# A change to a kernel

A Trainium2 kernel in raw Bass. Each change is traced through the code before it is run; then its result is given, and at the end why.

## The inputs

From the reference program:

~~~python
D_MODEL = 1024
BATCH = 1
SEQ = 256
DEPTH = 1
N_META = 16
CHUNK = 128
PAD = CHUNK - N_META
CONF_WIDTH = D_MODEL
CONF_KERNEL = 31
SSM_INNER = 2 * D_MODEL
SSM_HEAD_DIM = 64
SSM_HEADS = SSM_INNER // SSM_HEAD_DIM
SSM_GROUPS = 4
SSM_STATE = 128
SSM_CONV = 7
XBC_WIDTH = SSM_INNER + 2 * SSM_GROUPS * SSM_STATE
N_BRANCHES = 2
N_EXPERTS = 16
CAPACITY_FACTOR = 2
EXPERT_FF = 2 * D_MODEL
OFF_CONF = 0
OFF_Z = OFF_CONF + 2 * CONF_WIDTH
OFF_XBC = OFF_Z + SSM_INNER
OFF_DT = OFF_XBC + XBC_WIDTH
OFF_GATE = OFF_DT + 2 * SSM_HEADS
IN_WIDTH = OFF_GATE + N_BRANCHES * D_MODEL
EPS = 1e-6
GLA_HEADS = 4
GLA_DK = 64
GLA_DV = 128
GLA_GATE_RANK = 16
GLA_GATE_TEMP = 16.0
GLA_CHUNK = 64
SWA_HEADS = 8
SWA_KV_HEADS = 2
SWA_HEAD_DIM = 64
SWA_WINDOW = 128
SWA_BLOCK = 128
PEER_HEADS = 8
PEER_N_KEYS = 128
PEER_N_EXPERTS = PEER_N_KEYS * PEER_N_KEYS
PEER_QUERY_DIM = 256
PEER_TOPK = 16
PEER_TOKEN_BLOCK = 128
RMS_EPS = 1e-6
GLA_QK_WIDTH = GLA_HEADS * GLA_DK
def setup_inputs(seed=0):
    out = dict(first_inputs(seed))
    for name, value in second_inputs(seed + 1).items():
        if name != "x":
            out[name + "_2"] = value
    return out
def setup_inputs(seed=0):
    import zlib
    import numpy as np
    out = dict(_drawn_inputs(seed))
    spreads = {}
    factors = {'b_conf_dw': 3.736,
     'conf_ln_g': 6.147,
     'conf_ln_b': 6.094,
     'b_ssm_conv': 3.054,
     'ssm_d': 6.537,
     'w_ssm_norm': 4.605,
     'w_norm_ffn': 3.852,
     'norm1_g_2': 7.273,
     'norm2_g_2': 64.0,
     'b_gla_alpha_2': 8.0,
     'gla_norm_g_2': 24.645,
     'swa_sinks_2': 40.28,
     'swa_norm_g_2': 64.0,
     'final_g_2': 8.111}
    for name, (base, spread) in spreads.items():
        noise = np.random.default_rng([zlib.crc32(name.encode()), seed]).standard_normal(out[name].shape)
        drawn = base * np.exp(spread * noise) if base else spread * noise
        out[name] = __import__('jax').numpy.asarray(drawn.astype(out[name].dtype))
    for name, factor in factors.items():
        out[name] = (out[name] * factor).astype(out[name].dtype)
    return out
~~~

## The kernel

This version passes the check below. Parts that the changes do not touch are left out, as marked.

~~~python
from contextlib import ExitStack
import concourse.bass as bass
from concourse import mybir
P = 128
F32 = mybir.dt.float32
F32R = mybir.dt.float32r
U32 = mybir.dt.uint32
ACT = mybir.ActivationFunctionType
ALU = mybir.AluOpType
AX_X = mybir.AxisListType.X
D = 1024
KT = D // P
SEQ = 256
META = 16
T = META + SEQ
TT = ((0, 128), (128, 128), (256, T - 256))
EPS = 1e-6
CONF_TAPS = 31
CONF_PAD = CONF_TAPS // 2
# ... lines 20 to 24 left out
GROUPS = 4
# ... lines 26 to 32 left out
EXPERTS = 16
CAP = 2 * T // EXPERTS
FF = 2 * D
FT = FF // P
FIRST = 1
RING = 4
SLOT = 4096
# ... lines 40 to 50 left out
        self.sem, self.n = sem, 0
# ... lines 52 to 55 left out
    def link(self, eng, ins):
        self.step(ins)
        eng.wait_ge(self.sem, self.n)
# ... lines 59 to 64 left out
        self.freed = {}
# ... lines 66 to 75 left out
    def load(self, sp, i):
        if i >= RING:
            sp.wait_ge(*self.freed[i - RING])
        self.fetch(sp, i)
# ... lines 80 to 94 left out
    neg, exp, w_out, log_out = (s.sem(f"{name}_{k}") for k in ("neg", "exp", "w", "log"))
# ... lines 96 to 120 left out
SCANS = (FWD, BWD)
SCAN_COLS = [sum(n for _, n, _ in scan) for scan in SCANS]
DECAYS = 3
SCAN_ALL = sum(SCAN_COLS)
# ... lines 125 to 127 left out
ADA_AT = 288
# ... lines 129 to 164 left out
def mixer(nc, s):
    w, ps = s.t1, s.ps
    tiles, ada = plan_mixer(s)
    pos = {(kind, m): t for t, (kind, m, _, _) in enumerate(tiles)}
# ... lines 169 to 191 left out
        w.freed[unit] = (ada_done, k + 1)
# ... lines 193 to 213 left out
    with nc.Block() as block:
        @block.gpsimd
        def _(pool):
# ... lines 217 to 225 left out
            pool.affine_select(out=s.since[:, :, :], in_=s.since[:, :, :], compare_op=ALU.is_ge, fill=0.0,
                               base=0, pattern=[[P, len(TT)], [-1, T]], channel_multiplier=1).then_inc(masks, 1)
# ... lines 228 to 235 left out
        def _(sp):
# ... lines 237 to 240 left out
            before = {tiles[pos["ssm", m]][2]: m + 1 for m in range(1, 3)}
            for i in range(len(w.units)):
                w.load(sp, i)
                if i == ada[-1] + RING:
                    sp.wait_ge(ada_out, 1 + HALVES - 8)
                    for q in range(4):
                        sp.dma_start(s.mod48[q // 2:48:2, 64 * (q % 2):64 * (q % 2) + 64], s.modrow[32 * q:32 * q + 1, :, :])\
# ... lines 248 to 268 stand in the diff
            def convolve(padded, out, ms, taps, bias, n_taps, done):
                for j in range(n_taps):
                    for m in ms:
                        tap = taps[:, m * n_taps + j:m * n_taps + j + 1]
                        src = padded[:, m, j:j + T]
                        if j == 0:
                            ins = dve.tensor_scalar(out[:, m, :], src, tap, bias[:, m:m + 1], ALU.mult, ALU.add)
                        else:
                            dve.wait_ge(s.dve.sem, s.dve.n - (len(ms) - 1))
# ... lines 278 to 283 left out
                    if j == n_taps - 2:
                        dve.wait_ge(s.dve.sem, s.dve.n)
# ... lines 286 to 290 left out
            def conv_conf():
                for half in range(2):
# ... lines 293 to 296 left out
                    part = s.cpad[:, 4 * half:4 * half + 4, CONF_PAD:CONF_PAD + T]
# ... lines 298 to 459 left out
            for m in range(KT):
# ... lines 461 to 467 left out
                dve.tensor_tensor(s.u[:, m, :], s.u[:, m, :], s.gates[:, KT + m, :], ALU.add).then_inc(evac_d, 1)
# ... lines 469 to 482 left out
            link(dve.tensor_tensor(s.mod[:, :], ps[:, 3, 0:48], s.col("ada_b"), ALU.add))
            for m in range(KT):
                t = pos["out", m]
                dve.wait_ge(tiled, t + 1)
                dve.tensor_tensor(s.h[:, m, :], s.h[:, m, :], ps[:, t % 2, 0:T], ALU.add).then_inc(evac_d, 1)
                if m + 2 < KT:
                    lower_weights(parts_of[pos["out", m + 2]][0])
# ... lines 490 to 496 stand in the diff
                if t >= 2:
                    pe.wait_ge(*evac[t - 2])
                bank = ps[:, t % 2, :]
                if kind == "dt":
                    for j, (t0, n) in enumerate(TT):
                        for k in range(KT):
                            last = pe.matmul(bank[0:n, j * 64:j * 64 + 64], s.u[:, k, t0:t0 + n], wt[:, k, :],
                                             start=k == 0, stop=k == KT - 1)
                elif kind in ("sum", "var"):
                    pe.wait_ge(*((conf_done, KT) if kind == "sum" else (centred2, 1)))
                    src = s.conf if kind == "sum" else lngrid
                    for k in range(KT):
                        last = pe.matmul(bank[:, 0:T], s.ones[:, :], src[:, k, :], start=k == 0, stop=k == KT - 1)
                elif t not in parts_of:
                    for k in range(KT):
                        last = pe.matmul(bank[:, 0:T], wt[:, k, c:c + P], s.u[:, k, :], start=k == 0, stop=k == KT - 1)
                else:
                    hi, hi_sem, lo, lo_sem = {"conf": (s.conf_hi, c_hi, s.conf_lo, c_lo), "ssm": (s.y_hi, y_hi, s.y_lo, y_lo),
                                              "out": (s.m_hi, m_hi, s.u_lo, m_lo)}.get(kind, (s.u_hi_mid, u_hi, s.u_lo_mid, u_lo))
                    if t == mid[0]:
                        pe.wait_ge(u_lo, 1)
                    for n in parts_of[t]:
                        k0 = parts[n][1]
                        pe.wait_ge(w_hi, n + 1)
                        for src, sem in ((hi, hi_sem), (lo, lo_sem)):
                            for k in range(KT):
                                if m == 0 and t not in mid:
                                    pe.wait_ge(sem, k0 + k + 1)
# ... lines 525 to 530 stand in the diff
                                             start=False, stop=n == parts_of[t][-1] and k == KT - 1)
                last.then_inc(tiled, 1)
            def ada_products(k):
                wt = w.wait(pe, ada[k])
                at = 64 * k if k < 8 else ADA_AT
# ... lines 536 to 538 left out
                if k >= 8:
                    pe.wait_ge(y_out, k - 7)
# ... lines 541 to 554 left out
            def turn_sums():
                pe.wait_ge(sums, 1)
                for j, (t0, n) in enumerate(TT):
                    last = pe.matmul(ps[0:n, 3, 64 * j:64 * j + 64], s.csT[:, t0:t0 + n], s.ident[0:64, 0:64],
                                     is_transpose=True, start=True, stop=True)
# ... lines 560 to 567 left out
            def turn_x(i):
                j, q = i // 4, i % 4
                t0, n = TT[j]
# ... lines 571 to 574 left out
                for r in range(4):
                    last = pe.matmul(ps[0:n, 5 + i % 3, P * r:P * r + P], s.xbc[:, 4 * q + r, t0:t0 + n], s.ident[:, :],
                                     is_transpose=True, start=True, stop=True)
                last.then_inc(xt, 1)
            def rows(h):
# ... lines 580 to 585 left out
            def scan_pair(p):
# ... lines 587 to 589 left out
                for d in range(2):
                    for j, (t0, n) in enumerate(TT):
                        c0, width, at = SCANS[d][j]
# ... lines 593 to 598 left out
            def sum_squares(ms):
                for m in ms:
                    pe.wait_ge(squared, m + 1)
                    pe.matmul(ps[:, 7, 0:T], s.ones[:, :], s.sq[:, m % 4, :], start=m == 0, stop=m == IT - 1,
                              skip_group_check=True).then_inc(y_sum, 1)
# ... lines 604 to 655 left out
            for m in range(KT):
                proj(pos["ssm", m])
                if m == 3:
                    pe.wait_ge(ada_sent, 16 * 4)
# ... lines 660 to 680 stand in the diff
            def round_weights(n):
                act.wait_ge(*w.ready[parts[n][0]])
# ... lines 683 to 685 left out
                act.activation(upper_part(n), weights_of(n), ACT.Copy).then_inc(w_hi, 1)
# ... lines 687 to 718 left out
            def decays(h):
# ... lines 720 to 722 left out
                for d in range(2):
                    for j, (t0, n) in enumerate(TT):
                        c0, width, at = SCANS[d][j]
# ... lines 726 to 822 left out
            act.activation(s.std[:, :], ps[:, 7, 0:T], ACT.Sqrt, bias=s.eps[:, 0:1], scale=1.0 / INNER).then_inc(ystd, 1)
# ... lines 824 to 827 left out
            for m in range(KT):
                for n in parts_of[pos["ssm", m]]:
                    round_weights(n + 2)
                act.wait_ge(evac_d, KT + m + 1)
                act.activation(s.m_hi[:, m, :], s.u[:, m, :], ACT.Copy).then_inc(m_hi, 1)
            for m in range(KT):
                if m + 2 < KT:
                    round_weights(parts_of[pos["out", m + 2]][0])
                act.wait_ge(evac_d, 2 * KT + m + 1)
                act.activation(s.conf[:, m, :], s.h[:, m, :], ACT.Square).then_inc(hsq, 1)
SLOTS = EXPERTS * CAP
HALF = 64
PAIR = HALF + CAP
# ... lines 841 to 855 stand in the diff
    def source(e, u):
        if u < 8:
            rows = (s.d["w_gate"], s.d["w_up"])[u % 2][e, 256 * (u // 2):256 * (u // 2) + 256, :]
# ... lines 859 to 891 stand in the diff
            sp.wait_ge(products, 8 * e + u + 1 + FIRST)
        else:
            sp.wait_ge(down, 4 * e + u - 8 + 1 + FIRST)
# ... lines 895 to 936 stand in the diff
                                last = pe.matmul(s.ps[HALF * j:HALF * j + CAP, 2 * c + u % 2, :],
                                                 s.tokens[:, 2 * (u // 2) + k, :],
# ... lines 939 to 944 stand in the diff
                        last = pe.matmul(s.ps[:, 4, PAIR * q:PAIR * q + PAIR],
                                         s.hidden[:, c, :].rearrange("t (p q) -> t q p", q=4)[:, q, :],
                                         s.ident[0:PAIR, 0:PAIR], is_transpose=True, start=True, stop=True)
                    last.then_inc(turned, 1)
                    pe.wait_ge(turned_out, 2 * e + c + 1)
                    for j in range(2):
                        wd = arrived(pe, e, 8 + 2 * c + j)
                        for q in range(4):
                            for half in range(2):
                                last = pe.matmul(s.ps[HALF * half:HALF * half + CAP, 5, :],
                                                 s.hidden_t[:, c, q, HALF * j:HALF * j + CAP],
                                                 wd[q // 2][:, 1024 * (q % 2) + 512 * half:1024 * (q % 2) + 512 * half + 512],
# ... lines 957 to 1058 stand in the diff
            link(dve.tensor_tensor(exp[:, :, :], ps[:, 7, EXPERTS:4 * EXPERTS].rearrange("p (j e) -> p j e", j=3),
                                   s.row3[:, 0:3].unsqueeze(2).to_broadcast([P, 3, EXPERTS]), ALU.mult))
# ... lines 1061 to 1116 stand in the diff
GLA_BLOCKS = SEQ // GLA_BLOCK
KEPT = [GLA_BLOCK * b * (b + 1) // 2 for b in range(GLA_BLOCKS + 1)]
LIMIT = 80.0
QT = SEQ // P
SWA_HEADS = 8
SWA_ORDER = (0, 4, 1, 5, 2, 6, 3, 7)
def second_mixer(nc, s):
    w, ps, u0, x, m1 = s.w, s.ps, s.in2_first, s.x, s.m1
# ... lines 1125 to 1133 left out
    (squared, gains, summed, var, root, rstd, spread, scaled, normed, x_done, tiled, evac, alpha,
# ... lines 1135 to 1137 left out
     sspread, scat, out, added, x_sq, sum2, root2, rstd2, spread2, scaled2, normed2) = (s.sem(f"mix2_{k}") for k in names)
# ... lines 1139 to 1144 left out
    pos = {(kind, i): t for t, (kind, i, _) in enumerate(tiles)}
    FIRST_TILES = 5
    w.freed[U_QK] = (tiled, FIRST_TILES)
    w.freed[U_MIX] = (tiled, pos["v_swa", 0] + 1)
    w.freed[U_QS] = (tiled, pos["q_swa", 3] + 1)
    w.freed[U_V] = (tiled, pos["v", 1] + 1)
    w.freed[U_R] = (tiled, pos["r", 3] + 1)
# ... lines 1152 to 1184 left out
            def proj(t):
                kind, i, bank = tiles[t]
                before = [q for q in range(t) if tiles[q][2] == bank]
                if before:
                    pe.wait_ge(evac, before[-1] + 1)
                unit = w.wait(pe, {"k_swa": U_MIX, "q_swa": U_QS, "v": U_V, "v_swa": U_MIX, "r": U_R}[kind])
                if kind == "v":
                    for k in range(KT):
                        last = pe.matmul(ps[:, bank, :], m1[:, k, P * i:P * i + P], unit[:, k, :], start=k == 0, stop=k == KT - 1)
                elif kind == "v_swa":
                    for j in range(QT):
                        for k in range(KT):
                            last = pe.matmul(ps[:, bank, P * j:P * j + P], m1[:, k, P * j:P * j + P], unit[:, k, P + 16:2 * P + 16],
                                             start=k == 0, stop=k == KT - 1)
                else:
                    for k in range(KT):
                        last = pe.matmul(ps[:, bank, 0:SEQ], unit[:, k, P * i:P * i + P], m1[:, k, :], start=k == 0, stop=k == KT - 1)
                last.then_inc(tiled, 1)
# ... lines 1203 to 1615 left out
BATCHES = 2
TOKENS = 4
ROWS = 4
HELD = 4
LISTS_AHEAD = 48.0
LISTS_A_KEY = 1.5
SPREAD_A_KEY = 1.5
# ... lines 1623 to 1625 left out
        self.shifted, self.listed, self.hot = [], [], []
def list_work(dve, s, pace, sems):
    scores_out, shifted, exped, lists = sems
    link = lambda ins: s.dve.link(dve, ins)
# ... lines 1630 to 1723 left out
            def rest(i):
                dve.wait_ge(hi_done, i + 1)
                dve.tensor_tensor(s.row_lo[:, i % 2, :], s.rows[i % ROWS], s.row_hi[:, i % 2, :].bitcast(F32),
                                  ALU.subtract).then_inc(lo_done, 1)
# ... lines 1728 to 1803 left out
            def load(i):
                src = s.d["peer_u"][i] if i < KEYS else s.d["peer_v"][:, i - KEYS, :]
                sp.dma_start(s.rows[i % ROWS], src).then_inc(row_in[i % ROWS], 16)
# ... lines 1807 to 2006 left out
        sb = opener(stage)
# ... lines 2008 to 2021 left out
        sb = opener(stage)
# ... lines 2023 to 2039 left out
        s.held, rows = sb("held", [P, HELD, SEQ]), sb("rows", [P, 2, D])
        flat = s.u[:, :, :].rearrange("p k t -> p (k t)")
        s.rows = [rows[:, 0, :], rows[:, 1, :], flat[:, 0:D], flat[:, D:2 * D]]
# ... lines 2043 to 2050 left out
def build_program(nc, d, out):
    s = Core()
    s.nc, s.d, s.out = nc, d, out
    with ExitStack() as whole:
# ... lines 2055 to 2057 left out
        s.sem = lambda name: whole.enter_context(nc.semaphore(name))
        s.ps = whole.enter_context(nc.psum_tensor("ps", [P, 8, 512], F32))
        keep = opener(whole)
        s.dve = Chain(s.sem("dve_step"))
        s.small = keep("small", [P, SMALL_COLS])
        s.col = lambda name: s.small[:, SMALL[name][0]:SMALL[name][0] + SMALL[name][1]]
        s.ident, s.ones = keep("ident", [P, P]), keep("ones", [P, P])
        s.iota, s.row, s.eps = keep("iota", [P, T]), keep("row", [P, len(TT)]), keep("eps", [P, 1])
        s.std, s.gain, s.mod = keep("std", [P, T]), keep("gain", [P, KT]), keep("mod", [P, 48])
# ... lines 2067 to 2070 left out
        s.lists_t = keep("lists_t", [P, 3, SEQ])
# ... lines 2072 to 2075 left out
        s.w = Weights(ring, [s.sem(f"slot{i}_in") for i in range(RING)])
        s.w_router = opener(first_part)("w_router", [P, KT, EXPERTS])
        flat = s.lists_t[:, :, :].rearrange("p a b -> p (a b)")
        s.diag = [flat[:, P * k:P * k + P] if k < 6 else s.std[:, P * (k - 6):P * (k - 6) + P] for k in range(KT)]
# ... lines 2080 to 2082 left out
        s.sem = stage_sem
        s.expert_in, s.router_in = [s.sem(f"expert_in{q}") for q in range(EXPERT_RING)], s.sem("router_in")
        s.first_in = [s.sem(f"first_in{q}") for q in range(AHEAD)]
        plan_weights(s)
        s.load_expert_unit = expert_loader(s)
        with ExitStack() as early:
# ... lines 2089 to 2102 stand in the diff
                sb2 = opener(inner)
                sb2("cb_parts", [P, GROUPS, SCAN_ALL])
                flat = sb2("xpad_parts", [P, XT * (T + 2 * SSM_PAD)], F32R)
                at = 2 * SLOT - GROUPS * SCAN_ALL
                s.conf_hi = flat[:, at:at + KT * T].rearrange("p (k t) -> p k t", k=KT)
# ... lines 2108 to 2114 left out
            s.t1 = Weights(half.rearrange("p (q n) -> p q n", q=RING), [s.sem(f"column{i}_in") for i in range(RING)], first=3)
# ... lines 2116 to 2134 left out
            s.modrow = sb("modrow", [P, HALVES, 64])
            flat = s.xbc[:, IT:XT, :].rearrange("p k t -> p (k t)")
            s.xd = flat[:, 0:2 * 2 * 3 * P].rearrange("p (b d j c) -> p b d j c", b=2, d=2, j=3)
            s.mod48 = flat[0:48, 12 * P:13 * P]
            mixer(nc, s)
# ... lines 2140 to 2160 stand in the diff
        second_block(nc, s, opener, first_part)
def plan_weights(s):
    w, d = s.w, s.d
# ... lines 2164 to 2223 left out
~~~

## The check

Each version is built for the chip and then run in the instruction-level simulator with its race detector on. The run must end, and the outputs must be finite and agree with the reference within bounds. A version can fail by a data race, a semaphore race, a deadlock, NaN or inf, wrong values, a read of memory that it has not written, or a refusal by the build. The simulator fills memory that was never written with NaN and refuses most reads of bytes that still belong to an earlier tile.

## Change 1, to the kernel above

~~~diff
--- before.py
+++ after.py
@@ -248,21 +248,21 @@
                           .then_inc(ada_sent, 16)
                 if i in before:
                     sp.wait_ge(pair_done, PAIRS)
-                    s.load_expert_unit(sp, 0, AHEAD + before[i])
+                    s.load_expert_unit(sp, 0, before[i])
                 if i == tiles[pos["conf", 0]][2]:
                     sp.dma_start(s.w_router[:, :, :], s.d["w_router"].rearrange("(k p) e -> p k e", p=P)).then_inc(s.router_in, 16)
             sp.wait_ge(tiled, pos["ssm", KT - 1] + 1)
-            for u in range(AHEAD - 1):
+            s.load_expert_unit(sp, 0, 0)
+            for r in range(2):
                 for part in range(2):
-                    s.load_expert_unit(sp, 0, u, part)
-            s.load_expert_unit(sp, 0, AHEAD - 1, 0)
-            s.load_expert_unit(sp, 0, AHEAD)
+                    s.load_expert_unit(sp, 0, FIRST_ROOM + r, part)
+            s.load_expert_unit(sp, 0, FIRST_ROOM + 2, 0)
             sp.wait_ge(tiled, pos["out", 3] + 1)
-            s.load_expert_unit(sp, 0, AHEAD + 4)
+            s.load_expert_unit(sp, 0, 4)
             sp.wait_ge(tiled, pos["out", 7] + 1)
-            s.load_expert_unit(sp, 0, AHEAD - 1, 1)
-            s.load_expert_unit(sp, 0, AHEAD + 1)
-            s.load_expert_unit(sp, 0, AHEAD + 5)
+            s.load_expert_unit(sp, 0, 1)
+            s.load_expert_unit(sp, 0, 5)
+            s.load_expert_unit(sp, 0, FIRST_ROOM + 2, 1)
         @block.vector
         def _(dve):
             link = lambda ins: s.dve.link(dve, ins)
@@ -490,7 +490,7 @@
             dve.wait_ge(evac_d, 3 * KT)
         @block.tensor
         def _(pe):
-            def proj(t):
+            def proj(t, before_lower=None):
                 kind, m, unit, c = tiles[t]
                 if unit is not None:
                     wt = w.wait(pe, unit)
@@ -525,6 +525,8 @@
                                 last = pe.matmul(bank[:, 0:T], upper_part(n)[:, k, :], src[:, k0 + k, :],
                                                  start=src is hi and k0 + k == 0, stop=False)
                         last.then_inc(hi_used, 1)
+                        if before_lower is not None:
+                            before_lower()
                         pe.wait_ge(w_lo, n + 1)
                         for k in range(KT):
                             last = pe.matmul(bank[:, 0:T], weights_of(n, s.t1_lower)[:, k, :], hi[:, k0 + k, :],
@@ -660,21 +662,22 @@
                     pe.matmul(ps[:, 3, 0:48], s.mod48[0:48, :], s.ident[0:48, 0:48], is_transpose=True,
                               start=True, stop=True).then_inc(ada_t, 1)
             def norm_sums(m):
-                pe.wait_ge(hsq, m + 1)
+                pe.wait_ge(evac_d, 2 * KT + m + 1)
                 if m == 0:
                     pe.wait_ge(ystd, 1)
                     pe.wait_ge(router, 1)
                 for j, (t0, n) in enumerate(TT):
-                    pe.matmul(ps[0:n, 7, j:j + 1], s.conf[:, m, t0:t0 + n], s.ones[:, 0:1], start=m == 0 and j == 0,
-                              stop=False, skip_group_check=True)
+                    pe.matmul(ps[0:n, 7, EXPERTS * (j + 1):EXPERTS * (j + 2)], s.h[:, m, t0:t0 + n], s.w_router[:, m, :],
+                              start=m == 0 and j == 0, stop=False, skip_group_check=True)
+                pe.wait_ge(hsq, m + 1)
                 for j, (t0, n) in enumerate(TT):
-                    pe.matmul(ps[0:n, 7, EXPERTS * (j + 1):EXPERTS * (j + 2)], s.h[:, m, t0:t0 + n], s.w_router[:, m, :],
-                              start=False, stop=m == KT - 1, skip_group_check=True)
-            for m in range(KT):
+                    pe.matmul(ps[0:n, 7, j:j + 1], s.conf[:, m, t0:t0 + n], s.ones[:, 0:1], start=False,
+                              stop=m == KT - 1, skip_group_check=True)
+            for m in range(KT - 1):
                 proj(pos["out", m])
-                if m >= 2:
-                    norm_sums(m - 2)
-            norm_sums(KT - 2)
+                if m >= 1:
+                    norm_sums(m - 1)
+            proj(pos["out", KT - 1], before_lower=lambda: norm_sums(KT - 2))
             norm_sums(KT - 1)
         @block.scalar
         def _(act):
@@ -841,15 +844,18 @@
 ROUNDS = -(-CAP // 8)
 EXPERT_RING = 6
 AHEAD = 3
-SMALL_ROOMS = 1056
+FIRST_ROOM = 6
+BELOW_ROOMS = 9376
 UNITS = 12
+def in_room(e, u):
+    return isinstance(e, int) and e == 0 and FIRST_ROOM <= u < FIRST_ROOM + AHEAD
 def expert_place(e, u):
-    q = (u + EXPERT_RING - AHEAD) % EXPERT_RING
-    return q, UNITS // EXPERT_RING * e + (u - AHEAD) // EXPERT_RING + 1
+    i = UNITS * e + u - (AHEAD if UNITS * e + u >= FIRST_ROOM + AHEAD else 0)
+    return i % EXPERT_RING, i // EXPERT_RING + 1
 def expert_rows(s, e, u):
-    if isinstance(e, int) and UNITS * e + u < AHEAD:
-        return s.first_rows[u]
-    q = expert_place(0, u)[0]
+    if in_room(e, u):
+        return s.first_rows[u - FIRST_ROOM]
+    q = expert_place(e if isinstance(e, int) else 1, u)[0]
     slot = s.extra[:, q - 2, :] if q in (2, 3) else s.w.slots[:, (q + 2) % EXPERT_RING, :]
     return [slot[:, 2048 * k:2048 * k + 2048] for k in range(2)]
 def expert_loader(s):
@@ -859,33 +865,38 @@
             return rows.rearrange("(p k) f -> p k f", k=2)
         return s.d["w_down"][e, 512 * (u - 8):512 * (u - 8) + 512, :].rearrange("(p k n) m -> p k (n m)", k=2, n=2)
     def load(sp, e, u, part=None):
-        if UNITS * e + u < AHEAD:
-            sp.dma_start(s.first_rows[u][part], source(e, u)[:, part, :]).then_inc(s.first_in[u], 16)
+        if in_room(e, u):
+            r = u - FIRST_ROOM
+            sp.dma_start(s.first_rows[r][part], source(e, u)[:, part, :]).then_inc(s.first_in[r], 16)
         else:
             q = expert_place(e, u)[0]
             slot = s.extra[:, q - 2, :] if q in (2, 3) else s.w.slots[:, (q + 2) % EXPERT_RING, :]
             sp.dma_start(slot.rearrange("p (k f) -> p k f", k=2), source(e, u)).then_inc(s.expert_in[q], 16)
     return load
 def experts(nc, s):
-    names = ("rstd3", "std3", "shifted", "exp", "aff", "turned", "lists", "lists_t", "index_rows", "onehot", "tok", "tok_zero",
-             "tok_out", "tok_rest", "gathered", "gathered_out", "cleared")
-    (rstd3, std3, shifted, exped, aff_ready, turned_aff, lists, lists_t, index_rows, onehot_ready, tok, tok_zero,
-     tok_out, tok_rest, gathered, gathered_out, cleared) = (s.sem(f"route_{k}") for k in names)
-    names = ("picked", "products", "silu", "hidden", "turned", "turned_out", "down", "y", "onehot", "scattered", "added")
-    (picked, products, silu, hidden, turned, turned_out, down, y_out, onehot, scattered, added) = (
-        s.sem(f"expert_{k}") for k in names)
+    names = ("rstd3", "std3", "shifted", "exp", "aff", "turned", "aff_t", "placed", "place_t", "marked", "tok", "tok_zero",
+             "tok_out", "slot_at")
+    (rstd3, std3, shifted, exped, aff_ready, turned_aff, aff_t_out, placed, place_t, marked, tok, tok_zero,
+     tok_out, slot_at) = (s.sem(f"route_{k}") for k in names)
+    names = ("hot", "gathered", "tokens", "pick_row", "rows", "products", "silu", "hidden", "turned", "turned_out", "down", "y",
+             "matched", "spread", "scattered", "added", "cleared")
+    (hot, gathered, tokens_in, pick_row, rows_out, products, silu, hidden, turned, turned_out, down, y_out,
+     matched, spread, scattered, added, cleared) = (s.sem(f"expert_{k}") for k in names)
     w, load, ps, aff, exp = s.w, s.load_expert_unit, s.ps, s.aff, s.aff_exp
-    HALF_SLOTS = SLOTS // 2
+    place_cols = ps[:, 7, 0:3 * EXPERTS].rearrange("p (j e) -> p j e", j=3)
     def by_block(bank, r):
         return bank.rearrange("t (b k s p) -> t b k s p", b=2, k=2, s=2)[:, r // 2, :, r % 2, :]
-    def tok_part(part, j, q):
-        return part[0:TT[j][1], j, 512 * q:512 * q + 512]
+    def gathered_at(half):
+        return s.ps[:, 6 + half, T:T + 4 * CAP]
     def arrived(pe, e, u):
-        if isinstance(e, int) and UNITS * e + u < AHEAD:
-            pe.wait_ge(s.first_in[u], 32)
+        if in_room(e, u):
+            pe.wait_ge(s.first_in[u - FIRST_ROOM], 32)
+        elif isinstance(e, int):
+            q, count = expert_place(e, u)
+            pe.wait_ge(s.expert_in[q], 16 * count)
         else:
-            q, count = expert_place(0, u)
-            pe.wait_ge(s.expert_in[q], 16 * (UNITS // EXPERT_RING) * e + 16 * count)
+            q, count = expert_place(1, u)
+            pe.wait_ge(s.expert_in[q], 16 * (UNITS // EXPERT_RING) * e + 16 * (count - UNITS // EXPERT_RING))
         return expert_rows(s, e, u)
     def freed(sp, e, u):
         if u < 8:
@@ -895,42 +906,46 @@
     with nc.Block() as block:
         @block.sync
         def _(sp):
-            for i in range(AHEAD, UNITS * EXPERTS - EXPERT_RING):
-                freed(sp, i // UNITS, i % UNITS)
-                load(sp, (i + EXPERT_RING) // UNITS, (i + EXPERT_RING) % UNITS)
+            ringed = [(e, u) for e in range(EXPERTS) for u in range(UNITS) if not in_room(e, u)]
+            for i in range(len(ringed) - EXPERT_RING):
+                freed(sp, *ringed[i])
+                load(sp, *ringed[i + EXPERT_RING])
             for i in range(4):
                 freed(sp, EXPERTS - 1, 7 + i)
                 w.fetch(sp, s.in2_first + i)
         @block.gpsimd
         def _(pool):
-            def pick(half, e):
-                pool.wait_ge(products, 8 * e + 8 * EXPERTS // 2 * half + FIRST)
-                pool.tensor_copy(s.tokens[:, :, :], s.picked[half][:, :, bass.ds(e * CAP, CAP)]).then_inc(picked, 1)
-            for part in (s.tok_hi, s.tok_lo):
-                pool.memset(part[:, 2, :].bitcast(F32), 0.0).then_inc(tok_zero, 1)
-            pool.wait_ge(gathered_out, KT)
-            with pool.Fori(0, EXPERTS // 2) as e:
-                pick(0, e)
-            pool.wait_ge(gathered_out, 2 * KT)
-            with pool.Fori(0, EXPERTS // 2) as e:
-                pick(1, e)
+            def mark_row(e):
+                pool.wait_ge(rows_out, e)
+                pool.tensor_copy(s.pick_row[:, :], s.ident[0:EXPERTS, bass.ds(e, 1)].to_broadcast([EXPERTS, PAIR]))\
+                    .then_inc(pick_row, 1)
+            def mark_tokens(e):
+                pool.wait_ge(gathered, 2 * e)
+                pool.tensor_copy(s.hot[:, :, :], s.onehot[:, :, bass.ds(e * CAP, CAP)]).then_inc(hot, 1)
+            pool.memset(s.tok[:, 2, :], 0.0).then_inc(tok_zero, 1)
+            pool.tensor_copy(s.pick_row[:, :], s.ident[0:EXPERTS, 0:1].to_broadcast([EXPERTS, PAIR])).then_inc(pick_row, 1)
+            pool.wait_ge(marked, 2)
+            mark_tokens(1)
+            with pool.Fori(1, EXPERTS - 1) as e:
+                mark_row(e)
+                mark_tokens(e + 1)
+            mark_row(EXPERTS - 1)
         @block.tensor
         def _(pe):
-            def gather(half):
-                for m in range(KT):
-                    i = KT * half + m
-                    if i >= 2:
-                        pe.wait_ge(gathered_out, i - 1)
-                    for j in range(3):
-                        for part in (s.tok_hi, s.tok_lo):
-                            last = pe.matmul(ps[:, 6 + i % 2, 0:HALF_SLOTS], part[:, j, P * m:P * m + P],
-                                             s.onehot[:, j, HALF_SLOTS * half:HALF_SLOTS * (half + 1)],
-                                             start=j == 0 and part is s.tok_hi, stop=j == 2 and part is s.tok_lo)
+            def gather(e):
+                pe.wait_ge(hot, e + 1)
+                for half in range(2):
+                    for m in range(4):
+                        for j in range(3):
+                            last = pe.matmul(gathered_at(half)[:, CAP * m:CAP * m + CAP],
+                                             s.tok[:, j, P * (4 * half + m):P * (4 * half + m) + P], s.hot[:, j, :],
+                                             start=j == 0, stop=j == 2)
                     last.then_inc(gathered, 1)
-            def expert(e):
-                pe.wait_ge(picked, e + 1)
+            def expert(e, gather_next=True):
                 for u in range(8):
                     rows = arrived(pe, e, u)
+                    if u % 4 == 0:
+                        pe.wait_ge(tokens_in, 2 * e + u // 4 + 1)
                     for k in range(2):
                         for c in range(2):
                             for j in range(2):
@@ -939,6 +954,13 @@
                                                  rows[k][:, 1024 * c + 512 * j:1024 * c + 512 * j + 512],
                                                  start=u < 2 and k == 0, stop=u >= 6 and k == 1)
                     last.then_inc(products, 1)
+                if gather_next:
+                    gather(e + 1)
+                pe.wait_ge(pick_row, e + 1)
+                pe.wait_ge(added, KT * e + FIRST)
+                for bank, values in ((6, s.place_at), (7, s.aff_t)):
+                    last = pe.matmul(s.ps[0:PAIR, bank, 0:T], s.pick_row[:, :], values[:, :], start=True, stop=True)
+                last.then_inc(rows_out, 1)
                 for c in range(2):
                     pe.wait_ge(hidden, 2 * e + c + 1 + FIRST)
                     for q in range(4):
@@ -957,102 +979,107 @@
                                                  start=c + j + q == 0, stop=c == 1 and j == 1 and q == 3)
                         last.then_inc(down, 1)
                 pe.wait_ge(y_out, e + 1)
-                pe.wait_ge(onehot, e + 1)
+                pe.wait_ge(spread, e + 1)
                 for m in range(KT):
                     r = HALF * (m // 4)
                     pe.wait_ge(added, KT * e + max(m - 1, 0) + FIRST)
                     pe.matmul(s.ps[:, 6 + m % 2, 0:T], s.y[r:r + CAP, P * (m % 4):P * (m % 4) + P],
                               s.spread[r:r + CAP, :], start=True, stop=True).then_inc(scattered, 1)
+            def turn_tokens(i):
+                j, q = i // 2, i % 2
+                t0, n = TT[j]
+                for r in range(4):
+                    k = 4 * q + r
+                    last = pe.matmul(by_block(ps[0:n, i, :], r), s.h[:, k, t0:t0 + n],
+                                     s.diag[k].rearrange("q (p k) -> q k p", k=2), start=True, stop=True)
+                last.then_inc(tok, 1)
             for sem in (products, turned, down, scattered):
                 pe.sem_inc(sem, FIRST)
-            for j, (t0, n) in enumerate(TT):
-                for q in range(2):
-                    for r in range(4):
-                        k = 4 * q + r
-                        last = pe.matmul(by_block(ps[0:n, 2 * j + q, :], r), s.h[:, k, t0:t0 + n],
-                                         s.diag[k].rearrange("q (p k) -> q k p", k=2), start=True, stop=True)
-                    last.then_inc(tok, 1)
+            for i in range(3):
+                turn_tokens(i)
             pe.wait_ge(aff_ready, 1)
             for j, (t0, n) in enumerate(TT):
                 last = pe.matmul(ps[0:EXPERTS, 6, t0:t0 + n], aff[0:n, j, :], s.ident[0:n, 0:n],
                                  is_transpose=True, start=True, stop=True)
             last.then_inc(turned_aff, 1)
-            pe.wait_ge(lists, 1)
-            pe.wait_ge(tok_out, 2)
-            pe.wait_ge(tok_rest, 2)
-            for half in range(2):
-                pe.matmul(ps[:, half, 0:HALF_SLOTS], s.ones[0:EXPERTS, :], s.apart[:, HALF_SLOTS * half:HALF_SLOTS * (half + 1)],
-                          start=True, stop=True).then_inc(index_rows, 1)
-            pe.wait_ge(lists, 2)
-            pe.wait_ge(tok_out, 3)
-            pe.wait_ge(tok_rest, 3)
-            for q, rows in enumerate((s.index2, s.aff2)):
-                last = pe.matmul(ps[0:PAIR, 2, EXPERTS * q:EXPERTS * q + EXPERTS], rows[:, :],
-                                 s.ident[0:EXPERTS, 0:EXPERTS], is_transpose=True, start=True, stop=True)
-            last.then_inc(lists_t, 1)
-            pe.wait_ge(tok_zero, 2)
-            pe.wait_ge(tok_rest, 6)
-            pe.wait_ge(onehot_ready, 1)
+            for i in range(3, 6):
+                turn_tokens(i)
+            pe.wait_ge(placed, 1)
+            for j, (t0, n) in enumerate(TT):
+                last = pe.matmul(place_cols[0:n, j, :], s.place_at[:, t0:t0 + n], s.ident[0:EXPERTS, 0:EXPERTS],
+                                 is_transpose=True, start=True, stop=True)
+            last.then_inc(place_t, 1)
+            pe.wait_ge(tok_zero, 1)
+            pe.wait_ge(tok_out, 6)
             gather(0)
             pe.wait_ge(cleared, 1)
+            pe.wait_ge(marked, 2)
+            pe.wait_ge(aff_t_out, 1)
             expert(0)
-            pe.wait_ge(added, KT + FIRST)
-            pe.wait_ge(onehot_ready, 2)
-            gather(1)
-            pe.wait_ge(gathered_out, 2 * KT)
-            with pe.Fori(1, EXPERTS) as e:
+            with pe.Fori(1, EXPERTS - 1) as e:
                 expert(e)
+            expert(EXPERTS - 1, gather_next=False)
         @block.scalar
         def _(act):
-            def store_picked(half):
-                for m in range(KT):
-                    i = KT * half + m
-                    act.wait_ge(gathered, i + 1)
-                    act.activation(s.picked[half][:, m, :],
-                                   ps[:, 6 + i % 2, 0:HALF_SLOTS], ACT.Copy).then_inc(gathered_out, 1)
-            def expert(e):
+            def store_tokens(e):
+                for half in range(2):
+                    act.wait_ge(gathered, 2 * e + half + 1)
+                    act.activation(s.tokens[:, 4 * half:4 * half + 4, :], gathered_at(half).rearrange("p (m c) -> p m c", m=4),
+                                   ACT.Copy).then_inc(tokens_in, 1)
+            def expert(e, gather_next=True):
                 for c in range(2):
                     act.wait_ge(products, 8 * e + 7 + FIRST)
                     act.wait_ge(hidden, 2 * e + FIRST)
                     act.activation(s.silu[:, c, :], s.ps[0:PAIR, 2 * c, :], ACT.Silu).then_inc(silu, 1)
+                if gather_next:
+                    store_tokens(e + 1)
                 act.wait_ge(down, 4 * e + 4 + FIRST)
                 act.wait_ge(scattered, KT * e + FIRST)
                 act.activation(s.y[:, :], s.ps[0:PAIR, 5, :], ACT.Copy).then_inc(y_out, 1)
             act.activation(s.row3[:, 0:3], ps[:, 7, 0:3], ACT.Sqrt, bias=s.eps[:, 0:1], scale=1.0 / D).then_inc(std3, 1)
-            act.wait_ge(rstd3, 1)
+            act.activation(s.slot_at[:, 1:2], s.eps[:, 0:1], ACT.Exp)
+            act.wait_ge(shifted, 1)
+            act.activation(exp[:, :, :], exp[:, :, :], ACT.Exp).then_inc(exped, 1)
             for i in range(6):
                 j, q, n = i // 2, i % 2, TT[i // 2][1]
-                if i == 1:
-                    act.wait_ge(shifted, 1)
-                    act.activation(exp[:, :, :], exp[:, :, :], ACT.Exp).then_inc(exped, 1)
                 if j == 2:
-                    act.wait_ge(tok_zero, 2)
+                    act.wait_ge(tok_zero, 1)
+                if i == 5:
+                    act.wait_ge(turned_aff, 1)
+                    act.activation(s.aff_t[:, :], ps[0:EXPERTS, 6, 0:T], ACT.Copy).then_inc(aff_t_out, 1)
                 act.wait_ge(tok, i + 1)
-                act.activation(tok_part(s.tok_hi, j, q), ps[0:n, i, :], ACT.Copy, scale=s.row3[0:n, j:j + 1])\
+                act.activation(s.tok[0:n, j, 512 * q:512 * q + 512], ps[0:n, i, :], ACT.Copy, scale=s.row3[0:n, j:j + 1])\
                    .then_inc(tok_out, 1)
-            store_picked(0)
+            store_tokens(0)
             expert(0)
-            store_picked(1)
-            with act.Fori(1, EXPERTS) as e:
+            with act.Fori(1, EXPERTS - 1) as e:
                 expert(e)
+            expert(EXPERTS - 1, gather_next=False)
         @block.vector
         def _(dve):
             link = lambda ins: s.dve.link(dve, ins)
-            def rest(i):
-                j, q, n = i // 2, i % 2, TT[i // 2][1]
-                dve.wait_ge(tok_out, i + 1)
-                dve.scalar_tensor_tensor(tok_part(s.tok_lo, j, q), ps[0:n, i, :], s.row3[0:n, j:j + 1],
-                                         tok_part(s.tok_hi, j, q).bitcast(F32), ALU.mult, ALU.subtract).then_inc(tok_rest, 1)
-            def mark(half):
-                dve.wait_ge(index_rows, half + 1)
-                for j in range(3):
-                    last = dve.tensor_scalar(s.onehot[:, j, HALF_SLOTS * half:HALF_SLOTS * (half + 1)],
-                                             ps[:, half, 0:HALF_SLOTS], s.row[:, j:j + 1], None, ALU.is_equal)
-                last.then_inc(onehot_ready, 1)
+            def expert(e):
+                for c in range(2):
+                    dve.wait_ge(silu, 2 * e + c + 1)
+                    dve.wait_ge(products, 8 * e + 8 + FIRST)
+                    dve.wait_ge(turned, 2 * e + FIRST)
+                    dve.tensor_tensor(s.hidden[:, c, :], s.silu[:, c, :], s.ps[0:PAIR, 2 * c + 1, :], ALU.mult)\
+                       .then_inc(hidden, 1)
+                dve.wait_ge(rows_out, e + 1)
+                dve.wait_ge(scattered, KT * e + FIRST)
+                dve.tensor_scalar(s.spread[:, :], s.ps[0:PAIR, 6, 0:T], s.slot_at[0:PAIR, 0:1], None, ALU.is_equal).then_inc(matched, 1)
+                dve.wait_ge(matched, e + 1)
+                dve.tensor_tensor(s.spread[:, :], s.spread[:, :], s.ps[0:PAIR, 7, 0:T], ALU.mult).then_inc(spread, 1)
+                for c in range(2):
+                    dve.wait_ge(turned, 2 * e + c + 1 + FIRST)
+                    dve.wait_ge(down, 4 * e + FIRST)
+                    dve.tensor_copy(s.hidden_t[:, c, :, :], s.ps[:, 4, 0:4 * PAIR].rearrange("p (q t) -> p q t", q=4))\
+                       .then_inc(turned_out, 1)
+                for m in range(KT):
+                    dve.wait_ge(scattered, KT * e + m + 1 + FIRST)
+                    dve.tensor_tensor(s.h[:, m, :], s.h[:, m, :], s.ps[:, 6 + m % 2, 0:T], ALU.add).then_inc(added, 1)
             for sem in (hidden, added):
                 dve.sem_inc(sem, FIRST)
-            dve.memset(s.index2[:, :], -1.0)
-            link(dve.memset(s.aff2[:, :], 0.0))
             dve.wait_ge(std3, 1)
             dve.reciprocal(s.row3[:, 0:3], s.row3[:, 0:3]).then_inc(rstd3, 1)
             dve.wait_ge(rstd3, 1)
@@ -1061,56 +1088,40 @@
             link(dve.tensor_reduce(s.row3[:, 3:6], exp[:, :, :], AX_X, ALU.max))
             dve.tensor_tensor(exp[:, :, :], exp[:, :, :], s.row3[:, 3:6].unsqueeze(2).to_broadcast([P, 3, EXPERTS]),
                               ALU.subtract).then_inc(shifted, 1)
-            rest(0)
+            dve.memset(ps[:, 7, 0:3 * EXPERTS], 0.0)
+            dve.tensor_scalar(s.row3[:, 6:7], s.row[:, 0:1], float(HALF), -float(HALF), ALU.is_ge, ALU.mult)
             dve.wait_ge(exped, 1)
             link(dve.tensor_reduce(s.row3[:, 3:6], exp[:, :, :], AX_X, ALU.add))
             link(dve.reciprocal(s.row3[:, 3:6], s.row3[:, 3:6]))
             dve.tensor_tensor(aff[:, :, :], exp[:, :, :], s.row3[:, 3:6].unsqueeze(2).to_broadcast([P, 3, EXPERTS]),
                               ALU.mult).then_inc(aff_ready, 1)
-            for i in range(1, 4):
-                rest(i)
+            dve.scalar_tensor_tensor(s.slot_at[:, 0:1], s.row[:, 0:1], 1.0, s.row3[:, 6:7], ALU.add, ALU.add).then_inc(slot_at, 1)
             dve.wait_ge(turned_aff, 1)
-            link(dve.tensor_copy(s.work[:, :], ps[0:EXPERTS, 6, 0:T]))
+            values = ps[0:EXPERTS, 6, 0:T]
             for r in range(ROUNDS):
                 at = slice(8 * r, 8 * r + 8)
-                link(dve.max(s.top[:, at], s.work[:, :]))
-                link(dve.max_index(s.top_at[:, at], s.top[:, at], s.work[:, :]))
-                if r + 1 < ROUNDS:
-                    link(dve.match_replace(s.work[:, :], s.top[:, at], s.work[:, :], -1.0))
-            link(dve.tensor_copy(s.index2[:, 0:CAP], s.top_at[:, 0:CAP]))
-            dve.tensor_tensor(s.apart.rearrange("e (f c) -> e f c", f=EXPERTS),
-                              s.index2[:, 0:CAP].unsqueeze(1).to_broadcast([EXPERTS, EXPERTS, CAP]),
-                              s.ident[0:EXPERTS, 0:EXPERTS].unsqueeze(2).to_broadcast([EXPERTS, EXPERTS, CAP]), ALU.mult)\
-               .then_inc(lists, 1)
-            for c in (0, HALF):
-                if c:
-                    dve.tensor_copy(s.index2[:, c:c + CAP], s.top_at[:, 0:CAP])
-                last = dve.tensor_copy(s.aff2[:, c:c + CAP], s.top[:, 0:CAP])
-            last.then_inc(lists, 1)
-            rest(4)
-            rest(5)
-            mark(0)
-            mark(1)
-            dve.wait_ge(lists_t, 1)
-            link(dve.tensor_copy(s.list_t[:, :], ps[0:PAIR, 2, 0:2 * EXPERTS]))
+                link(dve.max(s.top[:, at], values))
+                if r == ROUNDS - 1:
+                    link(dve.memset(s.top[:, CAP:8 * ROUNDS], -1.0))
+                link(dve.match_replace(s.work[:, :], s.top[:, at], values, -1.0))
+                values = s.work[:, :]
+            link(dve.tensor_scalar(s.picked[:, :], s.work[:, :], -1.0, None, ALU.is_equal))
+            link(dve.tensor_tensor_scan(s.rank[:, :], s.picked[:, :], s.picked[:, :], 0.0, ALU.add, ALU.max))
+            dve.tensor_tensor(s.place_at[:, :], s.rank[:, :], s.picked[:, :], ALU.mult).then_inc(placed, 1)
+            dve.wait_ge(place_t, 1)
+            dve.tensor_tensor(s.hot[:, :, :], place_cols[:, :, 0:1].to_broadcast([P, 3, CAP]),
+                              s.iota[:, 1:CAP + 1].unsqueeze(1).to_broadcast([P, 3, CAP]), ALU.is_equal).then_inc(hot, 1)
+            dve.wait_ge(tok_out, 6)
             dve.memset(ps[:, 0:6, :], 0.0).then_inc(cleared, 1)
-            with dve.Fori(0, EXPERTS) as e:
-                dve.wait_ge(scattered, KT * e + FIRST)
-                dve.tensor_scalar(s.spread[:, :], s.iota[0:PAIR, :], s.list_t[:, bass.ds(e, 1)],
-                                  s.list_t[:, bass.ds(e + EXPERTS, 1)], ALU.is_equal, ALU.mult).then_inc(onehot, 1)
-                for c in range(2):
-                    dve.wait_ge(silu, 2 * e + c + 1)
-                    dve.wait_ge(products, 8 * e + 8 + FIRST)
-                    dve.wait_ge(turned, 2 * e + FIRST)
-                    dve.tensor_tensor(s.hidden[:, c, :], s.silu[:, c, :], s.ps[0:PAIR, 2 * c + 1, :], ALU.mult)\
-                       .then_inc(hidden, 1)
-                    dve.wait_ge(turned, 2 * e + c + 1 + FIRST)
-                    dve.wait_ge(down, 4 * e + FIRST)
-                    dve.tensor_copy(s.hidden_t[:, c, :, :], s.ps[:, 4, 0:4 * PAIR].rearrange("p (q t) -> p q t", q=4))\
-                       .then_inc(turned_out, 1)
-                for m in range(KT):
-                    dve.wait_ge(scattered, KT * e + m + 1 + FIRST)
-                    dve.tensor_tensor(s.h[:, m, :], s.h[:, m, :], s.ps[:, 6 + m % 2, 0:T], ALU.add).then_inc(added, 1)
+            for j in range(3):
+                last = dve.tensor_tensor(s.onehot[:, j, CAP:SLOTS].rearrange("p (e c) -> p e c", c=CAP),
+                                         place_cols[:, j, 1:EXPERTS].unsqueeze(2).to_broadcast([P, EXPERTS - 1, CAP]),
+                                         s.iota[:, 1:CAP + 1].unsqueeze(1).to_broadcast([P, EXPERTS - 1, CAP]), ALU.is_equal)
+            last.then_inc(marked, 2)
+            dve.wait_ge(slot_at, 1)
+            expert(0)
+            with dve.Fori(1, EXPERTS) as e:
+                expert(e)
             dve.wait_ge(added, KT * EXPERTS + FIRST)
 GLA_HEADS, GLA_DK, GLA_DV = 4, 64, 128
 GLA_BLOCK = 16
@@ -2089,14 +2100,11 @@
             s.extra = opener(early)("extra_early", [P, EXPERT_RING - RING, SLOT])
         with ExitStack() as ahead:
             sb = opener(ahead)
-            above = (EXPERT_RING - RING) * SLOT + 6 * D + KT * (SLOTS // 2) + SMALL_ROOMS
-            sb("room_above", [P, above])
-            s.first_room, picked = sb("first_room", [P, SLOT]), sb("picked_1", [P, KT, SLOTS // 2])
-            s.picked = [None, picked]
-            second = [picked[:, :, :].rearrange("p k t -> p (k t)"), s.u[:, :, :].rearrange("p k t -> p (k t)")]
+            sb("room_above", [P, (EXPERT_RING - RING) * SLOT + BELOW_ROOMS])
+            s.first_room, room = sb("first_room", [P, SLOT]), sb("half_room", [P, 2176])
             last_room = sb("last_room", [P, SLOT])
-            s.first_rows = [[room[:, 2048 * k:2048 * k + 2048] for k in range(2)] for room in (s.first_room, last_room)]
-            s.first_rows += [[rows[:, 0:2048] for rows in second]]
+            s.first_rows = [[room_[:, 2048 * k:2048 * k + 2048] for k in range(2)] for room_ in (s.first_room, last_room)]
+            s.first_rows += [[room[:, 0:2048], s.u[:, :, :].rearrange("p k t -> p (k t)")[:, 0:2048]]]
         with ExitStack() as stage:
             sb = opener(stage)
             with ExitStack() as inner:
@@ -2140,21 +2148,20 @@
         with ExitStack() as stage:
             sb = opener(stage)
             sb("extra_room", [P, EXPERT_RING - RING, SLOT])
-            s.tok_hi, s.tok_lo = sb("tok_hi", [P, 3, D], F32R), sb("tok_lo", [P, 3, D], F32R)
-            s.picked[0] = sb("picked_0", [P, KT, SLOTS // 2])
-            s.list_t = sb("list_t", [PAIR, 2 * EXPERTS])
-            s.aff, s.aff_exp, s.row3 = sb("aff", [P, 3, EXPERTS]), sb("aff_exp", [P, 3, EXPERTS]), sb("row3", [P, 6])
-            s.index2, s.aff2 = sb("index2", [EXPERTS, PAIR]), sb("aff2", [EXPERTS, PAIR])
+            s.tok = sb("tok", [P, 3, D])
+            s.onehot, s.hot = sb("onehot", [P, 3, SLOTS]), sb("hot", [P, 3, CAP])
+            s.tokens, s.spread = sb("tokens", [P, KT, CAP]), sb("spread", [PAIR, T])
+            s.aff, s.aff_exp, s.row3 = sb("aff", [P, 3, EXPERTS]), sb("aff_exp", [P, 3, EXPERTS]), sb("row3", [P, 8])
+            s.top, s.picked, s.rank = sb("top", [EXPERTS, 8 * ROUNDS]), sb("picked", [EXPERTS, T]), sb("rank", [EXPERTS, T])
+            s.place_at, s.aff_t = sb("place_at", [EXPERTS, T]), sb("aff_t", [EXPERTS, T])
+            s.pick_row, s.slot_at = sb("pick_row", [EXPERTS, PAIR]), sb("slot_at", [P, 2])
+            used = 3 * D + 3 * SLOTS + 104 + KT * CAP + T + 48 + 48 + 8 + 40 + 4 * T + 104 + 8
+            sb("below_rooms", [P, BELOW_ROOMS - used])
             s.work = s.std[0:EXPERTS, :]
-            s.top, s.top_at = sb("top", [EXPERTS, 8 * ROUNDS]), sb("top_at", [EXPERTS, 8 * ROUNDS], U32)
-            s.tokens, s.spread = sb("tokens", [P, KT, CAP]), sb("spread", [PAIR, T])
-            sb("small_rest", [P, 88])
-            sb("first_rooms", [P, 2 * SLOT + KT * (SLOTS // 2)])
+            sb("first_rooms", [P, 2 * SLOT + 2176])
             s.silu, s.hidden = (s.first_room[0:PAIR, 1024 * i:1024 * i + 1024].rearrange("p (c n) -> p c n", c=2) for i in range(2))
             s.hidden_t = s.first_room[:, 2048:2048 + 8 * PAIR].rearrange("p (c q t) -> p c q t", c=2, q=4)
             s.y = s.first_room[0:PAIR, 2048 + 8 * PAIR:2560 + 8 * PAIR]
-            s.onehot = sb("onehot", [P, 3, SLOTS], F32R)
-            s.apart = s.lists_t[:, :, :].rearrange("p a b -> p (a b)")[0:EXPERTS, 0:SLOTS]
             experts(nc, s)
         nc.clear_and_free_semaphores(list(stage_sems))
         nc.all_engine_barrier()
~~~

### Trace

Step 1. Hunks in order.
- mixer sp: preload order; units 0-5 go to ring slots q0-q5, units 6-8 to the rooms.
- mixer pe: `before_lower` hook; router sums before square sums in bank 7; `start` moves to the router matmul.
- constants: `FIRST_ROOM`, `BELOW_ROOMS`, `in_room`, `expert_place`, `expert_rows`, loader, `arrived`.
- experts sp: the `ringed` list. Pool: `pick_row` and `hot` marking replace `pick`.
- experts pe: per-expert `gather` into banks 6/7, columns 272:408; place rows into banks 6/7; `turn_tokens` is split around the affinity transposes.
- act: `aff_t` from bank 6, `tok`, `tokens`. dve: top-k from bank 6 into `s.work`, scan, `hot`, `onehot`, `spread`.
- program: rooms and new tiles; `s.work = s.std[0:EXPERTS, :]` stays.

Step 2. Ring arithmetic. `i = UNITS * e + u - (AHEAD if ... >= FIRST_ROOM + AHEAD else 0)`. For e=0, u=0..5 gives q0..q5, count 1; u=9,10,11 gives i=6,7,8, so q0,q1,q2, count 2. For e=1, u=0 gives i=9: q3, count 2. For e=15, u=11 gives i=188: q2, count 32. A register e waits for `32*e + 16*(count-2)` with count taken at e=1; e=1, u=0 gives 32 = 16*2, which agrees. e=2 advances i by 12, the same q and two more counts. The list holds 189 units, and `load(ringed[i + 6])` refills the q that `freed(ringed[i])` released. The tail frees (15,7),(15,8),(15,9),(15,10), which sit at q4,q5,q0,q1, hence `slots` 0,1,2,3, matching four fetches if `in2_first` is a multiple of four (that line is left out). The mixer preload fills q2,q3,q0,q4,q1,q5 at the same waits as before. This part holds.

Step 3. Does unit 6 in `first_room` clash with `silu`, `hidden`, `hidden_t` and `y`, which alias it? `products` starts at 1, so unit 6 of expert 0 takes it to 8. `act.wait_ge(products, 8 * e + 7 + FIRST)` waits for 8, so the silu write follows the last read of unit 6. `hidden` waits for `silu` and for 9. Closed by those two waits.

Step 4. Space. 3072+1632+104+272+272+48+48+8+40+1088+104+8 = 6696; `below_rooms` takes 2680, in total 9376. The old `above` less its extra part was 6144+2176+1056 = 9376, so the rooms keep their addresses. `half_room` is 2176, as `picked_1` was.

Step 5. Norm sums. The first matmul into bank 7 (`j == 0`, m=0, 128 rows) carries `start`; columns 0:3 and 16:64 are disjoint and find clear bits afterwards. `evac_d` at 2*KT+m+1 covers `s.h` for m. The hook runs `norm_sums(6)` in the middle of the open group for out 7; that group is in bank 7 % 2 or its neighbour (`t % 2`), not bank 7, so it is undisturbed.

Step 6. The split of `turn_tokens`. PE order is now `turn_tokens(0..2)`, wait `aff_ready`, three transposes, `.then_inc(turned_aff, 1)`, and only then `for i in range(3, 6): turn_tokens(i)`. Each reads `s.diag[k]` with k=4q+r. For i=3, j=1, q=1, so k=4..7; i=5 does the same with j=2.

The build lines say `s.diag = [flat[...] if k < 6 else s.std[:, P * (k - 6):P * (k - 6) + P] ...]`. So diag[6] is `s.std[:, 0:128]` and diag[7] is `s.std[:, 128:256]`.

Who writes `s.std` now? `s.work = s.std[0:EXPERTS, :]`, and DVE runs `dve.wait_ge(turned_aff, 1)`, then `dve.max(s.top[:, 0:8], values)`, then `dve.match_replace(s.work[:, :], ...)`, which writes partitions 0..15, columns 0..271. That covers 16 rows of both diagonals.

Does any wait put that write after the reads of turn 3 and turn 5? Between `turned_aff` and the first `match_replace`, DVE waits only on its own chain (`link`). Its `dve.wait_ge(tok_out, 6)` comes after `placed`, `place_t` and the `hot` write, far too late. PE does not wait for DVE between that increment and turns 3-5 either; its next wait is `placed`. `turned_aff` is raised by a matmul ahead of turns 3-5, and it says nothing of later ones. In the removed order all six turns preceded that increment, which is what had protected the alias.

So the DVE write of `s.std[0:16, 0:256]` and the PE reads of diag[6], diag[7] are unordered on every run. Five rounds follow and each rewrites `s.work`, so an overlap with turn 3 or 5 is also likely in time. If the write lands first, the diagonal's first 16 rows are replaced by affinities, and token columns come out wrong.

Step 7. Bank 6 in the same stretch. At i == 5 ACT runs `act.activation(s.aff_t[:, :], ps[0:EXPERTS, 6, 0:T], ACT.Copy)` after `turned_aff`; DVE reads the same rows of bank 6 in `dve.max` and the first `match_replace`, also after `turned_aff` alone. The Trainium skill's PSUM page counts a ScalarE read beside a VectorE read of one bank and quadrant as a collision. Whether they meet in time depends on ACT's place in its queue, but no semaphore separates them.

Step 8. Banks 6/7 in the expert loop. `gather(e + 1)` precedes `pe.wait_ge(added, KT * e + FIRST)`. Its earlier waits are `hot`, `tokens_in` and the weight arrivals; none covers DVE's last adds of expert e-1, which read `s.ps[:, 6 + m % 2, 0:T]`. The columns differ (272:408 against 0:272) but the bank is shared. The eight units usually leave time, yet the order is not given: a second, weaker conflict.

Step 9. Remaining places. Pool: `mark_tokens(1)` waits for `marked` 2 and `gathered` 2, both reachable before `expert(0)` needs `hot` 2; `mark_row(e)` waits for `rows_out` e. No cycle shows. `s.tok[:, 2, :]` is zeroed before the 16 real rows, by `tok_zero`. `place_cols` is zeroed before its 16-row block, and `placed` comes after it. `top` columns 34:40 become -1.0 before the last replace. VectorE instructions take one PSUM input each. Nothing here refuses the build.

Step 10. Weighing. The step 6 conflict needs no special schedule: two engines, one address range, no semaphore path, and it comes before any expert runs. Steps 7 and 8 point to the same class. Wrong values could follow, but the race detector should report first. The forecast is a data race on `s.std` between `match_replace` and the later `turn_tokens`.

Verdict before the run: it fails with a data race (chance of passing: 4 in 100).

### Result

The version failed with a data race.

~~~text
RaceCondition: Single-core race (core 0)
WRITE(std) without proper synchronization with prior op READ(std) which is PE instruction #2678, but this WRITE is only synchronized with PE instructions through #2667.
Prior Instruction I-6141 :  PE Matmult out=[dt.float32@ps_set+2816:[[4096, 16], [128, 2], [1, 64]]] in=[dt.float32@std_set:[[272, 128], [1, 2], [2, 64]], dt.float32@h_set+1888:[[2176, 128], [1, 16]]] start_tensor_calc=True stop_tensor_calc=True tile_size=(128, 32) tile_position=(0, 0) 
Current Instruction I-6814 : DVE MatchReplace wait:S[dve_step]>=405 out=[dt.float32@std_set:[[272, 16], [1, 272]]] in=[dt.float32@top_set:[[40, 16], [1, 8]], dt.float32@ps_set+3072:[[4096, 16], [1, 272]]] imm_value=-1.0  update:S[dve_step]++1
~~~

## Trying a fix

Step 6 names the pair: I-6814 writes `s.work` inside `s.std`; #2678 is turn 5 reading diag[6]; #2667, eleven matmuls earlier, ends the transposes. The repair must end the alias; separate storage keeps the split. Waits also close steps 7 and 8 and likewise unordered uses of banks 6 and 7.

~~~diff
--- before.py
+++ after.py
@@ -955,8 +955,9 @@
                                                  start=u < 2 and k == 0, stop=u >= 6 and k == 1)
                     last.then_inc(products, 1)
+                pe.wait_ge(added, KT * e + FIRST)
                 if gather_next:
                     gather(e + 1)
+                    pe.wait_ge(tokens_in, 2 * e + 4)
                 pe.wait_ge(pick_row, e + 1)
-                pe.wait_ge(added, KT * e + FIRST)
                 for bank, values in ((6, s.place_at), (7, s.aff_t)):
                     last = pe.matmul(s.ps[0:PAIR, bank, 0:T], s.pick_row[:, :], values[:, :], start=True, stop=True)
@@ -1012,8 +1013,8 @@
             pe.wait_ge(tok_zero, 1)
             pe.wait_ge(tok_out, 6)
+            pe.wait_ge(marked, 2)
+            pe.wait_ge(aff_t_out, 1)
             gather(0)
             pe.wait_ge(cleared, 1)
-            pe.wait_ge(marked, 2)
-            pe.wait_ge(aff_t_out, 1)
             expert(0)
             with pe.Fori(1, EXPERTS - 1) as e:
@@ -1045,10 +1046,10 @@
                 if j == 2:
                     act.wait_ge(tok_zero, 1)
-                if i == 5:
-                    act.wait_ge(turned_aff, 1)
-                    act.activation(s.aff_t[:, :], ps[0:EXPERTS, 6, 0:T], ACT.Copy).then_inc(aff_t_out, 1)
                 act.wait_ge(tok, i + 1)
                 act.activation(s.tok[0:n, j, 512 * q:512 * q + 512], ps[0:n, i, :], ACT.Copy, scale=s.row3[0:n, j:j + 1])\
                    .then_inc(tok_out, 1)
+            act.wait_ge(turned_aff, 1)
+            act.wait_ge(placed, 1)
+            act.activation(s.aff_t[:, :], ps[0:EXPERTS, 6, 0:T], ACT.Copy).then_inc(aff_t_out, 1)
             store_tokens(0)
             expert(0)
@@ -2156,7 +2157,7 @@
             s.place_at, s.aff_t = sb("place_at", [EXPERTS, T]), sb("aff_t", [EXPERTS, T])
             s.pick_row, s.slot_at = sb("pick_row", [EXPERTS, PAIR]), sb("slot_at", [P, 2])
-            used = 3 * D + 3 * SLOTS + 104 + KT * CAP + T + 48 + 48 + 8 + 40 + 4 * T + 104 + 8
+            used = 3 * D + 3 * SLOTS + 104 + KT * CAP + T + 48 + 48 + 8 + 40 + 5 * T + 104 + 8
             sb("below_rooms", [P, BELOW_ROOMS - used])
-            s.work = s.std[0:EXPERTS, :]
+            s.work = sb("work", [EXPERTS, T])
             sb("first_rooms", [P, 2 * SLOT + 2176])
             s.silu, s.hidden = (s.first_room[0:PAIR, 1024 * i:1024 * i + 1024].rearrange("p (c n) -> p c n", c=2) for i in range(2))
~~~

`work` no longer shares bytes with the diagonals, so no wait is needed between I-6814 and turns 3 to 5. The space total holds: `used` becomes 6968, the filler 2408, together 9376. The new risk is a deadlock from the waits: `placed`, `marked`, `added` and `tokens_in` each depend only on earlier PE work, so no cycle appears. A second fault hidden behind the first, likely in left-out lines, remains the main risk. Chance of passing: 80 in 100.

The patched version passed the check.

The run confirms that the separate `work` ends the race; it was not run on a chip. The bank 6 and 7 waits were not tested alone. They give up overlap: `marked` and `aff_t_out` now hold all of `gather(0)`, though `marked` is needed only for bank 7; a copy of `place_cols` taken before the `hot` increment should spare it. The try's "must end the alias" is too strong: a DVE wait for `tok` to reach 6 ahead of the first `match_replace` would also order the write after turn 5; it was not tried. The forecast's "depend only on earlier PE work" is false: `marked` also needs `tok_out`, which needs Pool's `tok_zero`.

## Why change 1 failed

The deciding rule, from the message and the code: storage that one engine still reads may be written by another only if a wait, directly or through other engines, orders the write after the last read. In the kernel before the change all six turns preceded `turned_aff`, which protected the same alias.

A chip is exposed too: the Trainium skill's architecture overview calls unsynchronised concurrent access a real hazard. Whether DVE wins there was not run.

The trace in hindsight. Step 6 decided it.

The failing run does not settle steps 7 and 8, since it stopped first, and the pass does not show that the check would have reported them. The patched version orders both: ACT copies `aff_t` after `placed`, and `pe.wait_ge(added, KT * e + FIRST)` precedes `gather(e + 1)`.

The trace missed further bank 6/7 conflicts: the place-row matmuls and DVE's `spread` reads of those rows against ACT's `store_tokens(e + 1)`, now held by the `tokens_in` wait, and `onehot` reading `place_cols` in bank 7 beside `gather(0)`, now held by `marked`.

Step 8's "usually leave time" is a guess; step 2's tail match rests on the left-out value of `in2_first`, as that step says.

To carry over. When matmuls are moved behind an increment that another engine waits on, list every buffer those matmuls read or write, aliases included, and check that no engine relying on that increment writes one that they read, or touches one that they write, unless another wait orders that access after them.
